# A change to a kernel

A Trainium2 kernel in Tile. Each change is traced through the code before it is run; then its result is given, and at the end why.

## The inputs

From the reference program:

~~~python
D_MODEL = 1024
BATCH = 1
SEQ = 1024
DEPTH = 2
HEAD_DIM = 64
A_Q_HEADS = 8
A_KV_HEADS = 2
A_GROUP = A_Q_HEADS // A_KV_HEADS
WINDOW = 128
BLOCK = 128
B_HEADS = 8
A_WIDTH = A_Q_HEADS * HEAD_DIM
A_KV_WIDTH = A_KV_HEADS * HEAD_DIM
B_WIDTH = B_HEADS * HEAD_DIM
ATTN_WIDTH = A_WIDTH + B_WIDTH
ATTN_SPLITS = (A_WIDTH, A_KV_WIDTH, A_KV_WIDTH, B_WIDTH, B_WIDTH, B_WIDTH, B_HEADS, ATTN_WIDTH)
ATTN_IN = sum(ATTN_SPLITS)
REL_BUCKETS = 32
REL_MAX_EXACT = 16
REL_MAX_DIST = 128
LRU_WIDTH = D_MODEL
LRU_BLOCKS = 8
LRU_BLOCK_W = LRU_WIDTH // LRU_BLOCKS
CONV_WIDTH = 4
LRU_C = 8.0
N_ATTN_LAYERS = (DEPTH + 1) // 2
N_LRU_LAYERS = DEPTH // 2
EPS = 1e-6
kernel_name = "hybrid_swa_fox_rglru_adaln"
_drawn_inputs = setup_inputs
def setup_inputs(seed: int = 0) -> dict:
    key = jax.random.key(seed)
    ks = jax.random.split(key, 22)
    nrm = lambda k, shape, s: jax.random.normal(k, shape, jnp.float32) * s
    a0 = jax.random.uniform(ks[19], (N_LRU_LAYERS, LRU_WIDTH), jnp.float32, 0.9, 0.999) ** (1.0 / LRU_C)
    return {
        "x": nrm(ks[0], (BATCH, SEQ, D_MODEL), 1.0),
        "c": nrm(ks[1], (BATCH, D_MODEL), 1.0),
        "rel_bias": nrm(ks[2], (REL_BUCKETS, A_Q_HEADS), 0.2),
        "norm_g": 1.0 + nrm(ks[3], (DEPTH, D_MODEL), 0.05),
        "ada_w": nrm(ks[4], (DEPTH, D_MODEL, 3 * D_MODEL), 0.3 * D_MODEL ** -0.5),
        "ada_b": nrm(ks[5], (DEPTH, 3 * D_MODEL), 0.02),
        "attn_w_in": nrm(ks[6], (N_ATTN_LAYERS, D_MODEL, ATTN_IN), D_MODEL ** -0.5),
        "attn_sinks": nrm(ks[7], (N_ATTN_LAYERS, A_Q_HEADS), 0.5),
        "attn_b_f": jax.random.uniform(ks[8], (N_ATTN_LAYERS, B_HEADS), jnp.float32, 1.0, 4.0),
        "attn_w_out": nrm(ks[9], (N_ATTN_LAYERS, ATTN_WIDTH, D_MODEL), ATTN_WIDTH ** -0.5),
        "lru_w_in": nrm(ks[10], (N_LRU_LAYERS, D_MODEL, 2 * LRU_WIDTH), D_MODEL ** -0.5),
        "lru_conv_w": nrm(ks[11], (N_LRU_LAYERS, CONV_WIDTH, LRU_WIDTH), CONV_WIDTH ** -0.5),
        "lru_conv_b": nrm(ks[12], (N_LRU_LAYERS, LRU_WIDTH), 0.02),
        "lru_w_a": nrm(ks[13], (N_LRU_LAYERS, LRU_BLOCKS, LRU_BLOCK_W, LRU_BLOCK_W), LRU_BLOCK_W ** -0.5),
        "lru_b_a": nrm(ks[14], (N_LRU_LAYERS, LRU_WIDTH), 0.02),
        "lru_w_x": nrm(ks[15], (N_LRU_LAYERS, LRU_BLOCKS, LRU_BLOCK_W, LRU_BLOCK_W), LRU_BLOCK_W ** -0.5),
        "lru_b_x": nrm(ks[16], (N_LRU_LAYERS, LRU_WIDTH), 0.02),
        "lru_lambda": jnp.log(a0) - jnp.log1p(-a0),
        "lru_w_out": nrm(ks[17], (N_LRU_LAYERS, LRU_WIDTH, D_MODEL), LRU_WIDTH ** -0.5),
        "final_g": 1.0 + nrm(ks[18], (D_MODEL,), 0.05),
    }
def setup_inputs(seed=0):
    import zlib
    import numpy as np
    out = dict(_drawn_inputs(seed))
    spreads = {}
    factors = {'rel_bias': 8.0,
     'norm_g': 7.075,
     'ada_b': 2.854,
     'attn_sinks': 200.0,
     'attn_b_f': 3.761,
     'lru_conv_b': 4.899,
     'lru_b_a': 42.905,
     'lru_b_x': 36.412}
    for name, (base, spread) in spreads.items():
        noise = np.random.default_rng([zlib.crc32(name.encode()), seed]).standard_normal(out[name].shape)
        drawn = base * np.exp(spread * noise) if base else spread * noise
        out[name] = __import__('jax').numpy.asarray(drawn.astype(out[name].dtype))
    for name, factor in factors.items():
        out[name] = (out[name] * factor).astype(out[name].dtype)
    return out
~~~

## The kernel

This version passes the check below. Parts that the changes do not touch are left out, as marked.

~~~python
import collections
import math
from contextlib import ExitStack, contextmanager
import numpy as np
import concourse.bass as bass
import concourse.tile as tile
from concourse import mybir
from concourse.masks import make_identity
from concourse._compat import with_exitstack
F32 = mybir.dt.float32
F32R = mybir.dt.float32r
AF = mybir.ActivationFunctionType
ALU = mybir.AluOpType
PSUM = bass.MemoryType.PSUM
WARM = 6
EARLY = 12
NS = 5
# ... lines 18 to 24 stand in the diff
KT = D // P
HALF = 512
NB = S // P
BIG = 3.0e38
EPS = 1e-6
C_C, C_G0, C_G1, C_FG = 0, 8, 16, 24
C_AB0, C_AB1 = 32, 56
C_CW, C_CB, C_BA, C_BX, C_LAM = 80, 112, 120, 128, 136
NCOL = 144
T_AK, T_AQ, T_GATE, T_BQ, T_BK, T_BV = 0, 1, 5, 13, 17, 21
def r32(ap):
    return ap.bitcast(F32)
# ... lines 37 to 59 left out
):
# ... lines 61 to 74 left out
    def paced(name):
        ordered.add(name)
        yield
        ordered.discard(name)
    act, dve, gp = Queue("act", nc.scalar), Queue("dve", nc.vector), Queue("gp", nc.gpsimd)
    pe, sync = Queue("pe", nc.tensor), Queue("sync", nc.sync)
    ALL = {"act", "dve", "gp", "pe", "sync"}
    def copy(out, in_, scale=1.0):
        act.activation(out, in_, AF.Copy, scale=scale)
    def mul(eng, out, a, b):
        eng.tensor_tensor(out=out, in0=a, in1=b, op=ALU.mult)
    def add(eng, out, a, b):
        eng.tensor_tensor(out=out, in0=a, in1=b, op=ALU.add)
    def sub(eng, out, a, b):
        eng.tensor_tensor(out=out, in0=a, in1=b, op=ALU.subtract)
    const = ctx.enter_context(tc.tile_pool(name="const", bufs=1))
    wp = ctx.enter_context(tc.tile_pool(name="wp", bufs=1))
    hl = ctx.enter_context(tc.tile_pool(name="hl", bufs=1))
# ... lines 93 to 97 left out
    def ps_mm(name):
        return psA.tile([P, 512], F32, tag="mm", name=name)
    def ps_s(name):
        return psB.tile([P, 512], F32, tag="s", name=name)
    def ps_t(name):
        return psX[0].tile([P, 512], F32, tag="t", name=name)
    def hl_tile(slot, name, dt=F32R):
        return hl.tile([P, KT, HALF], dt, tag=f"hl{slot}", name=name)
    def ps_o(name):
        return psA.tile([P, 512], F32, tag="o", name=name)
    ident = const.tile([P, P], F32, name="ident")
    make_identity(nc, ident)
    ones = const.tile([P, P], F32, name="ones")
    gp.memset(ones, 1.0)
    tiny = const.tile([P, 1], F32, name="tiny")
    gp.memset(tiny, 1e-30)
# ... lines 114 to 118 left out
    def log1p_exp_neg_abs(out, z, pool, shape, tag):
        n = [0]
        def t():
            n[0] += 1
            return pool.tile(shape, F32, tag=f"{tag}{n[0]}", name=f"{tag}{n[0]}", bufs=1)
        u, w, c, r, l = t(), t(), t(), t(), t()
        dve.tensor_scalar(out=u, in0=z, scalar1=-1.0, scalar2=None, op0=ALU.mult)
        dve.tensor_tensor(out=u, in0=u, in1=z, op=ALU.min)
        act.activation(u, u, AF.Exp)
        dve.tensor_scalar(out=w, in0=u, scalar1=1.0, scalar2=None, op0=ALU.add)
        dve.scalar_tensor_tensor(out=c, in0=w, scalar=-1.0, in1=u, op0=ALU.add, op1=ALU.subtract)
        dve.reciprocal(r, w)
        act.activation(l, w, AF.Ln)
        mul(dve, c, c, r)
        sub(dve, out, l, c)
    cact = const.tile([P, KT], F32, name="cact")
    ce = const.tile([P, KT], F32, name="ce")
    act.activation(ce, col[:, C_C : C_C + 8], AF.Exp, scale=-1.0)
    dve.tensor_scalar(out=ce, in0=ce, scalar1=1.0, scalar2=None, op0=ALU.add)
    dve.reciprocal(ce, ce)
    mul(dve, cact, ce, col[:, C_C : C_C + 8])
# ... lines 140 to 144 left out
    at = l0a.enter_context(tc.tile_pool(name="at", bufs=2, reuse_waits="tile"))
    NP = 4
    BUFS = {"P": NP, "Q": 4, "KH": 3, "KL": 4, "yr": 1}
    def t4(tag, name, dt=F32, bufs=None):
        bufs = bufs or BUFS[tag]
        return at.tile([P, 1024], dt, tag=tag, name=name, bufs=bufs)
    xh = []
    for h in range(2):
        t = gyp.tile([P, KT, HALF], F32, tag="gy", name=f"x_{h}")
        xh.append(t)
    mm = pe.matmul
    def tp(out, in_):
        pe.transpose(out, in_, ident)
    mod = const.tile([P, 2, 24], F32, name="mod")
    gsc = const.tile([P, 2, KT], F32, name="gsc")
    crow = const.tile([P, S], F32, name="crow")
    def mod_dot(t, row, lay, j, initial):
        dve.tensor_tensor_reduce(
            out=t, in0=t, in1=row, op0=ALU.mult, op1=ALU.add, scale=1.0, scalar=initial,
            accum_out=mod[:, lay, j : j + 1],
        )
    def mod_first(c, part):
        j = 8 * part + c
        mod_dot(parts[c][part], crow_ps, 0, j, col[:, C_AB0 + j : C_AB0 + j + 1])
        if part:
            g = col[:, C_G0 + c : C_G0 + c + 1]
            act.activation(gsc[:, 0, c : c + 1], mod[:, 0, j : j + 1], AF.Identity, bias=g, scale=g)
    def scale_of(lay, k0, k1):
        g0 = C_G0 + 8 * lay
        dve.scalar_tensor_tensor(
            out=gsc[:, lay, k0:k1], in0=mod[:, lay, 8 + k0 : 8 + k1], scalar=1.0, in1=col[:, g0 + k0 : g0 + k1],
# ... lines 176 to 190 stand in the diff
        y = pool.tile([P, 8], F32, tag="ny", name=f"ny_{name}", bufs=2)[:, : 2 * nt]
        dve.tensor_scalar(out=v, in0=psq[:, 0 : 2 * nt], scalar1=1.0 / D, scalar2=EPS, op0=ALU.mult, op1=ALU.add)
        act.activation(y, v, AF.Sqrt)
        dve.reciprocal(y, y)
        dve.scalar_tensor_tensor(out=t, in0=v, scalar=-0.5, in1=y, op0=ALU.mult, op1=ALU.mult)
        mul(dve, t, t, y)
        dve.scalar_tensor_tensor(out=v, in0=t, scalar=1.5, in1=y, op0=ALU.add, op1=ALU.mult)
        vb = pool.tile([P, nt, P], F32, tag=tags[0], name=f"vb_{name}", bufs=2)
        dve.tensor_copy(vb, v.rearrange("p (i two) -> p i two", two=2)[:, :, 0:1].to_broadcast([P, nt, P]))
        def spread():
            prs = (ps or ps_t)(f"rs_{name}")
            for i in range(nt):
                tp(prs[:, i * P : (i + 1) * P], vb[:, i])
            if ps:
                return prs
            rs = pool.tile([P, w], F32, tag=tags[1], name=f"rsb_{name}", bufs=2)
            copy(rs, prs[:, :w])
            return rs, prs
        return spread
    def modulate_in(h, k, prs):
# ... lines 211 to 228 stand in the diff
        return split_raw(load_w(src, shape, name), shape, name)
    def split_raw(raw, shape, name):
        hi = wp.tile(shape, F32R, tag="whi", name=f"whi_{name}", bufs=4)
        lo = wp.tile(shape, F32R, tag="wlo", name=f"wlo_{name}", bufs=4)
        split(raw, hi, lo)
        return hi, lo
    def load_tile(src, name):
        parts = [split_w(src[:, 4 * i : 4 * i + 4], [P, 4, P], f"{name}_{i}") for i in range(2)]
        return [(parts[k // 4][0][:, k % 4], parts[k // 4][1][:, k % 4]) for k in range(KT)]
    def load_raw(src, name):
        return [(load_w(src[:, 4 * i : 4 * i + 4], [P, 4, P], f"{name}_{i}"), f"{name}_{i}") for i in range(2)]
# ... lines 240 to 250 stand in the diff
        for h in range(2):
            ps = ps_mm(f"ps_{name}_{h}")
            gemm(ps, w, hh[h], hlo[h])
            use(h, ps)
    gy = [None, None]
    def use_gate(i, h, ps):
        sg = at.tile([P, HALF], F32, tag="pth", name=f"sg_{i}_{h}")
        act.activation(sg, ps, AF.Sigmoid)
        mul(dve, gy[h][:, i], ps, sg)
    wtags = iter(["KH"] * 3 + ["Q"] * 4 + ["KL"] * 2 + ["yr"])
# ... lines 261 to 265 left out
    def load_start(k):
        raws[k] = wp.tile([P, 4, P], F32, tag="whi", name=f"raws4_{k}", bufs=4)
# ... lines 268 to 276 left out
    def load_x(h):
        for k0, k1 in ((0, 2), (2, 4), (4, 6), (6, 7), (7, 8)):
            sync.dma_start(xh[h][:, k0:k1], xT[:, h, k0:k1])
    hl_ada = {}
    parts = {}
    def load_block(c):
        if c < 4:
            if c % 2 == 0:
                hl_ada[c // 2] = hl.tile([P, 2, 2, S], F32, tag=f"hl{2 + c // 2}", name=f"ada0_{c}")
            parts[c] = [hl_ada[c // 2][:, c % 2, i] for i in range(2)]
        elif c == 6:
            t = at.tile([P, 2, S], F32, tag="V", name=f"ada0_{c}")
            parts[c] = [t[:, i] for i in range(2)]
        else:
            parts[c] = [t4("KL" if c == 7 else "P", f"ada0_{c}_{i}") for i in range(2)]
        for i in (1, 0):
            sync.dma_start(parts[c][i], ada0[:, c, i])
        load_start(c)
    def squares(h):
        x = xh[h]
        t = at.tile([P, 4, HALF], F32, tag="V", name=f"sq_{h}")
        sq = [t[:, i] for i in range(4)]
        sq += [at.tile([P, HALF], F32, tag=t, name=f"sq_{t}_{h}_{i}") for t in ("pth", "ptl") for i in range(2)]
        for k in (0, 2, 4, 6, 7):
            act.activation(sq[k], x[:, k], AF.Square)
        for k in (1, 3):
            mul(dve, sq[k], x[:, k], x[:, k])
        add(dve if h else gp, sq[0], sq[0], sq[1])
        add(dve, sq[2], sq[2], sq[3])
        mul(dve, sq[5], x[:, 5], x[:, 5])
        for k in (4, 6):
            add(dve, sq[k], sq[k], sq[k + 1])
        return sq[0:KT:2]
# ... lines 310 to 313 left out
    vb8 = at.tile([P, KT, P], F32, tag="P", name="vb8", bufs=NP)
    gp.tensor_copy(vb8, cact.unsqueeze(2).to_broadcast([P, KT, P]))
    pw = ps_o("warm")
    def warm(n):
        for _ in range(n):
            mm(pw[:, :P], ones, ones, start=True, stop=True)
# ... lines 320 to 324 left out
    sq = squares(0)
    psq = norm_sums(sq, HALF, "n0_0", ps_s)
    mod_first(0, 1)
    warm(WARM)
    spread = rstd_of(psq, HALF, at, ("ptl", "pth"), "n0_0", ps_s)
    mod_first(0, 0)
    split_start(0)
    prs = spread()
    warm(WARM)
    modulate_in(0, 0, prs)
    sps = [(ps_mm, ps_o, ps_s)[i // 2](f"pst_{i}") for i in range(NS)]
# ... lines 336 to 341 left out
    ws, graw = [[]], {}
    for c in range(KT):
        if c + 1 < KT:
# ... lines 345 to 347 left out
            modulate_in(0, c + 1, prs)
        if c + 4 < KT:
            load_block(c + 4)
        if c == 3:
            graw[NS] = []
            for n in range(2):
                t = wp.tile([P, 4, P], F32, tag="wlo", name=f"raw_gate_{n}", bufs=4)
                sync.dma_start(t, gate_w(NS)[:, 4 * n : 4 * n + 4])
                graw[NS].append((t, f"gate_{NS}_{n}"))
            load_x(1)
            for i in range(NS + 1, KT):
                graw[i] = gate_raw(i)
        if c in (5, 6):
            ws[0] += half_of(graw[NS][c - 5])
        if c == 6:
            for i in range(2):
                copy(crow[:, i * HALF : (i + 1) * HALF], crow_ps[:, i * HALF : (i + 1) * HALF])
            sq = squares(1)
            add(dve, sq[2], sq[2], sq[3])
            add(dve, sq[0], sq[0], sq[1])
        for i in range(NS):
            for n, w in enumerate(start_w(i, c)):
                mm(sps[i], w, hh[0][:, c], start=(c == 0 and n == 0), stop=False)
        for i in range(NS):
            mm(sps[i], start_w(i, c)[0], hlo[0][:, c], start=False, stop=(c + 1 == KT))
    start.close()
    psX[0] = ctx.enter_context(tc.tile_pool(name="psT", bufs=2, space=PSUM))
    sync.dma_start(nsink, sinks.partition_broadcast(P))
    sync.dma_start(bfb, b_f.partition_broadcast(P))
    rbt = at.tile([32, 8], F32, tag="rbt", name="rbt", bufs=1)
    sync.dma_start(rbt, rel_bias)
    gy[0] = gyp.tile([P, KT, HALF], F32, tag="gy", name="gy_0")
    gy[1] = gyp.tile([P, KT, HALF], F32, tag="gy", name="gy_1")
    hh.append(hl_tile(2, "hh_1"))
# ... lines 382 to 426 stand in the diff
    units = collections.deque()
    for m in range(0, 32, 4):
        units += [(m, m + 1), (m + 2,), (m + 3,)] if m < 24 else [(m + i,) for i in range(4)]
    held = {1: 0, 2: 0}
    def fetch():
        while units and held[len(units[0])] < 3 - len(units[0]):
            u = units.popleft()
            n = len(u)
            held[n] += 1
            t = at.tile([P, 2, S], F32, tag="V", name=f"ada_{u[0]}") if n == 2 else t4("P", f"ada_{u[0]}").unsqueeze(1)
            sync.dma_start(t, ada[:, u[0] : u[0] + n])
            for i, m in enumerate(u):
                chunks[m] = t[:, i], n if i + 1 == n else 0
    def mod_steps(n):
        for _ in range(min(n, 32 - ndone[0])):
            m = ndone[0]
            lay, c0 = ((0, 16), (1, 0), (1, 8), (1, 16))[m // KT]
            j = c0 + m % KT
            t, n = chunks.pop(m)
            ab = C_AB0 + 24 * lay + j
            mod_dot(t, crow, lay, j, col[:, ab : ab + 1])
            ndone[0] += 1
            if n:
                held[n] -= 1
            fetch()
    NV = 264
    wvs, fraw = [], []
    def load_v(i):
        if i == 0:
            fraw.append(at.tile([P, KT, 8], F32, tag="sp5", name="wfr", bufs=1))
            sync.dma_start(fraw[0], wv[:, :, 128:136])
        return [load_w(wv[:, 4 * i : 4 * i + 4, c : c + P], [P, 4, P], f"wv_{i}_{c}") for c in (0, 136)]
    def split_v(i, raws):
        whi = at.tile([P, 4, NV], F32R, tag="KH", name=f"wvh_{i}", bufs=3)
        wlo = at.tile([P, 4, NV], F32R, tag="Q", name=f"wvl_{i}", bufs=4)
        split(fraw[0][:, 4 * i : 4 * i + 4], whi[:, :, 128:136], wlo[:, :, 128:136])
        for raw, c in zip(raws, (0, 136)):
            split(raw, whi[:, :, c : c + P], wlo[:, :, c : c + P])
        wvs.append((whi, wlo))
    fetch()
    oht = at.tile([32, 384], F32, tag="ptl", name="oht")
# ... lines 468 to 486 stand in the diff
            mm(pr[0:8, 0:384], rbt, oht, start=True, stop=True)
            add(dve, mrow, pr[0:8, 0:384], mrow)
            sync.dma_start(rd, mrow.unsqueeze(1).to_broadcast([8, RUN, 384]))
        if i == 2:
            rws = load_v(0)
        elif i == 4:
            split_v(0, rws)
# ... lines 494 to 499 stand in the diff
        return at.tile([P, NB, 2, P], F32R, tag="V", name=name, bufs=2)
    va, vb0 = vtile("va"), vtile("vb0")
    z = at.tile([P, NB, 8], F32, tag="fz", name="fz", bufs=1)
    for tb in range(NB):
        h, o = tb // 4, (tb % 4) * P
        ps = (ps_mm, ps_o)[tb % 2](f"ps_v_{tb}")
        for k in range(KT):
            whi, wlo = wvs[k // 4]
            for i, (a, b) in enumerate(((hh[h], whi), (hh[h], wlo), (hlo[h], whi))):
# ... lines 509 to 512 left out
        for v, c0 in ((va, 0), (vb0, 136)):
            src = ps[:, c0 : c0 + P].rearrange("p (h d) -> p h d", h=2)
            copy(v[:, tb, :, 0:64], src)
            sub(dve, v[:, tb, :, 64:128], src, r32(v[:, tb, :, 0:64]))
        add(dve, z[:, tb], ps[:, 128:136], bfb)
        mod_steps(1)
    mod_steps(2)
    lf = at.tile([P, NB, 8], F32, tag="lf", name="lf", bufs=1)
    log1p_exp_neg_abs(lf, z, at, [P, NB, 8], "sp")
    dve.scalar_tensor_tensor(out=lf, in0=z, scalar=0.0, in1=lf, op0=ALU.min, op1=ALU.subtract)
    gd = dram.tile([8, NB, S], F32, name="gd")
    def decay():
        t = t4("yr", "loc")
        loc = [t[32 * (n % 4) : 32 * (n % 4) + 8] for n in range(NB)]
        for q in range(2):
            pt = ps_t(f"lfT_{q}")
            for i in range(4):
                pe.transpose(pt[0:8, i * P : (i + 1) * P], lf[:, 4 * q + i], ident)
            for i in range(4):
                b = 4 * q + i
                dve.tensor_tensor_scan(
                    out=loc[b][:, b * P : (b + 1) * P], data0=ones[0:8], data1=pt[0:8, i * P : (i + 1) * P],
                    initial=0.0, op0=ALU.mult, op1=ALU.add,
                )
        for n in range(NB):
            if n:
                dve.tensor_scalar(
                    out=loc[n][:, : n * P], in0=loc[n - 1][:, : n * P], scalar1=loc[n - 1][:, n * P - 1 : n * P],
                    scalar2=None, op0=ALU.subtract,
                )
            sync.dma_start(gd[:, n, : (n + 1) * P], loc[n][:, : (n + 1) * P])
    bias = []
    for i in range(2):
# ... lines 546 to 551 left out
        bias.append(t)
    def use_q(q, name):
        def use(h, ps):
            o = slice(h * HALF, (h + 1) * HALF)
            for hd, (a, b) in enumerate(((0, 64), (64, 0))):
                copy(q[hd][a : a + 64, o], ps[a : a + 64], scale=-0.125)
                dve.scalar_tensor_tensor(
                    out=q[hd][b : b + 64, o], in0=ps[a : a + 64], scalar=-0.125,
                    in1=r32(q[hd][a : a + 64, o]), op0=ALU.mult, op1=ALU.subtract,
                )
        return use
    def use_k(kh, kl):
        def use(h, ps):
            o = slice(h * HALF, (h + 1) * HALF)
            for hd, (a, b) in enumerate(((0, 64), (64, 0))):
                copy(kh[hd][a : a + 64, o], ps[a : a + 64])
                lo = kl[hd][a : a + 64, o]
                sub(dve, lo, ps[a : a + 64], r32(kh[hd][a : a + 64, o]))
                if hd:
                    dve.tensor_copy(kh[hd][b : b + 64, o], r32(kh[hd][a : a + 64, o]))
                else:
                    copy(kh[hd][b : b + 64, o], ps[a : a + 64])
                gp.tensor_copy(kl[hd][b : b + 64, o], r32(lo))
# ... lines 575 to 577 left out
    def scores(ps, q, n, kh, kl, ks):
        nq = slice(n * P, (n + 1) * P)
        mm(ps, q[:, nq], kh[:, ks], start=True, stop=False)
        mm(ps, q[:, nq], kl[:, ks], start=False, stop=True)
    def split_t(pt, w, name):
        hi = at.tile([P, HALF], F32R, tag="pth", name=f"pth_{name}")
        lo = at.tile([P, HALF], F32R, tag="ptl", name=f"ptl_{name}")
        copy(hi[:, :w], pt[:, :w])
        sub(dve, lo[:, :w], pt[:, :w], r32(hi[:, :w]))
        return hi, lo
    def gather(o, y, hd, j):
        a, b = ((0, 64), (64, 0))[hd]
        tmp = at.tile([P, 2, P], F32, tag="tmp", name="tmp")
        copy(tmp[a : a + 64], o[b : b + 64])
        add(dve, y[a : a + 64, 2 * j : 2 * j + 2], o[a : a + 64], tmp[a : a + 64])
    def inverse(rs, j, name):
        rs = rs[:, 2 * j : 2 * j + 2]
        dve.reciprocal(rs, rs)
        rb = at.tile([P, 2, 2, 64], F32, tag="rb", name=f"rb_{name}")
        gp.tensor_copy(rb, rs.unsqueeze(3).to_broadcast([P, 2, 2, 64]))
        return rb
    def finish(y, rb, ti, j, name):
        h, off = (2 * j) // 4, (2 * j % 4) * P
        g = gy[h][:, ti, off : off + 256]
        pt = ps_t(f"rbT_{name}")
        for r in range(2):
            tp(pt[:, r * P : (r + 1) * P], rb[:, r].rearrange("p a b -> p (a b)"))
        mul(dve, g, pt[:, 0:256], g)
        mul(gp, g, g, y[:, 2 * j : 2 * j + 2].rearrange("p a b -> p (a b)"))
    def heads_out(name):
        y = t4("yr", f"y_{name}", bufs=1).rearrange("p (n q) -> p n q", n=NB)
        rs = at.tile([P, NB, 2], F32, tag="rs", name=f"rs_{name}")
        return y, rs
    def unit_a(p, j, q, kh, kl, out):
        kv = p // 2
        box = {}
        def score(r):
            y, rs = out()
            if r == 0:
                box["pr"] = t4("P", f"pA_{p}_{j}").rearrange("p (r h k) -> p r h k", r=2, h=2)
                box["sk"] = at.tile([P, 2, 2], F32, tag="sk", name=f"skA_{p}_{j}")
# ... lines 619 to 623 left out
            k0 = max(n - 1, 0) * P
# ... lines 625 to 654 left out
        def product(r):
            n = 2 * j + r
            f0 = 0 if n else 1
            if r == 0:
                box["o"] = ps_o(f"oA_{p}_{j}")
            o = box["o"]
            for i, src in enumerate(box[r]):
                for f in range(f0, 2):
                    mm(
# ... lines 664 to 671 left out
        def end():
            finish(out()[0], box["rb"], p, j, f"A_{p}_{j}")
        two = range(2)
        return {
# ... lines 676 to 678 left out
            "E": [(0.22, end)],
# ... lines 680 to 687 left out
    def unit_b(p, hd, j, src, out):
        hx = 2 * p + hd
        prs, box = [], {}
        def score(r, i):
            q, kh, kl, v = src()
            y, rs = out()
# ... lines 694 to 696 left out
            if i == 0:
                pr_ = t4("P", f"p{nm}")
                prs.append(pr_)
                sync.dma_start(pr_[:, :e], gd[hx, n, :e].partition_broadcast(P))
                gp.affine_select(
# ... lines 702 to 704 left out
                box["mn"] = at.tile([P, 2], F32, tag="mn", name=f"mn{nm}")
            pr_, mn = prs[r], box["mn"]
            a, b, bu = pieces(n)[i]
            ps = ps_s(f"s{nm}_{i}")
            scores(ps[:, : b - a], q[hd], n, kh[hd], kl[hd], slice(a, b))
            dve.tensor_tensor_reduce(
                out=pr_[:, a:bu], in0=ps[:, : bu - a], in1=pr_[:, a:bu], op0=ALU.add, op1=ALU.min,
                scale=1.0, scalar=BIG if i == 0 else mn[:, 0:1], accum_out=mn[:, i : i + 1],
            )
            if i == len(pieces(n)) - 1:
                act.activation(
                    pr_[:, :e], pr_[:, :e], AF.Exp, bias=mn[:, i : i + 1], scale=-1.0,
                    accum_out=rs[:, n, hd : hd + 1],
                )
                if hd and r:
                    box["rb"] = inverse(rs, j, f"B_{p}_{j}")
        def turn(mg):
            nm = f"B_{hx}_{j}_{mg}"
            pt = ps_t(f"pt{nm}")
            where, w = [], 0
            for m in (2 * mg, 2 * mg + 1):
                r0 = 1 if m == 2 * j + 1 else 0
                where.append((m, r0, w))
                for r in range(r0, 2):
                    tp(pt[:, w : w + P], prs[r][:, m * P : (m + 1) * P])
                    w += P
            box[mg] = (where, *split_t(pt, w, nm))
        def product(mg):
            v = src()[3]
            if mg == 0:
                box["o"] = ps_o(f"oB_{hx}_{j}")
            o = box["o"]
            where, hi, lo = box.pop(mg)
            for i, t in enumerate((hi, lo)):
                for m, r0, w0 in where:
                    mm(
# ... lines 741 to 745 left out
        def end():
            finish(out()[0], box["rb"], 4 + p, j, f"B_{p}_{j}")
        return {
            "S": [
                (2 * max(b - a, 128) / 2400, lambda r=r, i=i: score(r, i))
                for r in range(2) for i, (a, b, _) in enumerate(pieces(2 * j + r))
# ... lines 752 to 754 left out
            "E": [(0.22, end)] if hd else [],
            "P": 2,
        }
    def use_v(v, name):
        def use(h, ps):
            t = at.tile([P, HALF], F32, tag="tv", name=f"vt_{name}_{h}", bufs=1)
            copy(t, ps)
            def later():
                pt = ps_t(f"vT_{name}_{h}")
                for i in range(4):
                    tp(pt[:, i * P : (i + 1) * P], t[:, i * P : (i + 1) * P])
                for hd in range(2):
                    src = pt.rearrange("p (t h d) -> p t h d", t=4, h=2)[:, :, hd]
                    o = v[:, 4 * h : 4 * h + 4, hd]
                    copy(o[:, :, 0:64], src)
                    sub(dve, o[:, :, 64:128], src, r32(o[:, :, 0:64]))
# ... lines 771 to 777 stand in the diff
        for n, (_, ks, xs, use) in enumerate(jobs):
            if n + 1 < len(jobs):
                ws[n + 1] = jobs[n + 1][0]()
            else:
                ahead()
            w = ws.pop(n)
            for h, (xhi, xlo) in xs().items():
                ps = ps_mm(f"ps_fill_{h}")
                cnt = 0
                for k in ks:
                    whi, wlo = w[k]
                    for i, (a, b) in enumerate(((whi, xhi), (wlo, xhi), (whi, xlo))):
                        mm(ps, a, b[:, k], start=(k == ks[0] and i == 0), stop=(k == ks[-1] and i == 2))
# ... lines 791 to 796 stand in the diff
                    late.append(x)
    def both():
        return {h: (hh[h], hlo[h]) for h in range(2)}
    def lazy(make):
        got = []
        def get():
            if not got:
                got.append(make())
            return got[0]
        return get
    def job(ti, name, use):
        return (lazy(lambda: load_tile(wt[ti], name)), range(KT), both, use)
    kha = [t4("KH", f"kha_{i}", F32R) for i in range(2)]
    kla = [t4("KL", f"kla_{i}", F32R) for i in range(2)]
    def q_job(ti, name):
        q = lazy(lambda: qtiles(name))
        return q, job(ti, name, lambda h, ps: use_q(q(), name)(h, ps))
# ... lines 814 to 837 left out
    slots, first_slot = [], {}
# ... lines 839 to 841 left out
    due = collections.defaultdict(list)
    k = 0
    while ti_ < len(units) or any(x >= k for x in due):
        slot = list(due.pop(k, []))
        if ti_ < len(units) and ti_ in sdone and k > sdone[ti_] + GAP_T:
            u = units[ti_]
            if t_left is None:
# ... lines 849 to 858 left out
        if si < len(units):
            held = sum(u["P"] for n, u in enumerate(units[: si + 1]) if n not in tdone or tdone[n] + GAP_P >= k)
# ... lines 861 to 867 left out
        slots.append(slot)
        k += 1
    def weave(slots, gen, total, first=0):
        cost = [sum(c for c, _ in s) for s in slots]
        left = total - sum(next(gen) for _ in range(first))
        for i, slot in enumerate(slots):
            rest = sorted(cost[i:])
            level, acc = 0.0, 0.0
            for n, c in enumerate(rest):
# ... lines 877 to 883 left out
            for _, f in slot:
                f()
                budget[0] += part
                while budget[0] > 0 and gen is not None:
                    c = next(gen, None)
                    if c is None:
# ... lines 890 to 892 left out
        if gen is not None:
# ... lines 894 to 896 left out
    ordered.add("pe")
    def total(js):
        return sum(len(ks) * 3 * len(list(xs())) * MM for _, ks, xs, _ in js)
    for n, _ in enumerate(fill(jobs[0], jobs[1][0][0])):
        if n == 48:
            decay()
        elif n == 60:
# ... lines 904 to 912 left out
    def split_act(ti, h):
        if h == len(yh):
            yh.append(hl_tile(3 * h, f"yh_{h}"))
            if h:
                tags = ("Q", "Q", "KH", "KL")
                yl.append(Parts([t4(t, f"yl_1_{i}", F32R) for i, t in enumerate(tags)]))
            else:
                yl.append(hl_tile(1, "yl_0"))
        copy(yh[h][:, ti], gy[h][:, ti])
        sub(dve if ti % 2 else gp, yl[h][:, ti], gy[h][:, ti], r32(yh[h][:, ti]))
    def then_split(job):
        weights, ks, xs, use = job
# ... lines 925 to 932 stand in the diff
            out=xn, in0=ps, scalar=mod[:, lay, 16 + e : 17 + e], in1=xn, op0=ALU.mult, op1=ALU.add
        )
    x1, w7, wo = [], [], []
    def use_o0(e):
        def use(h, ps):
            residual(x1[0][:, e], ps, 0, e)
            with paced("act"):
                if e:
                    split_act(e - 1, 1)
            if e == 4:
                w7.append(at.tile([P, 2, KT, P], F32R, tag="V", name="w7"))
                for i in range(2):
                    es = slice(4 * i, 4 * i + 4)
                    raw = at.tile([P, 4, P], F32, tag="tv", name=f"w7raw_{i}", bufs=1)
                    sync.dma_start(raw, wo0.rearrange("e p k c -> p e k c")[:, es, KT - 1])
                    split(raw, w7[0][:, 0, es], w7[0][:, 1, es])
# ... lines 949 to 957 left out
    for i in range(7):
        weave(slots[cuts[i] : cuts[i + 1]], fill(jobs[i + 1], jobs[i + 2][0][0]), total(jobs[i + 1]), 0 if i else FIRST)
    def square_sum(sqa, xn, e, pool, name, tag="sq"):
        if e == 0:
            act.activation(sqa, xn, AF.Square)
        else:
            sq = pool.tile([P, xn.shape[-1]], F32, tag=tag, name=f"sq_{name}_{e}", bufs=2)
            act.activation(sq, xn, AF.Square)
            add(dve, sqa, sqa, sq)
    x1.append(hl_tile(2, "x1_0", F32))
    for e in range(KT):
        sync.dma_start(x1[0][:, e], xT[:, 0, e])
    split_act(KT - 2, 0)
# ... lines 971 to 973 left out
    weave(slots[cuts[7] :], fill(o0, lambda: load_o0c(0)), total(o0))
    split_act(KT - 1, 0)
    x1d = dram.tile([P, 2, KT, HALF], F32, name="x1d")
    x1.append(Parts([t4("P", f"x1_1_{i}") for i in range(4)]))
    h1h, h1l = [], []
    sqt = [t4("KH", f"sqs_{i}").rearrange("p (h s) -> p h s", h=2) for i in range(2)]
    sqa, sq7 = ([t[:, h] for h in range(2)] for t in sqt)
    def end_o0(h, e, ps):
        x = x1[h][:, e]
        residual(x, ps, 0, e)
        sync.dma_start(x1d[:, h, e], x)
        if h == 0 or e + 1 < KT:
            square_sum(sqa[h], x, e, at, f"o0_{h}", "pth")
        else:
            act.activation(sq7[h], x, AF.Square)
    class Chain:
# ... lines 990 to 1009 stand in the diff
        turn[0] += 1
        return (ps_mm, ps_o)[turn[0] % 2](name)
    def products_of(ps, w, xhi, xlo, parts):
        for k in range(KT):
            gemm(ps, w, xhi, xlo, [k], first=(k == 0), last=(k == KT - 1))
            if k in parts:
                parts[k]()
    def o0b(e):
        ps = (ps_s, ps_t)[e % 2](f"ps_o0b_{e}")
        gemm(ps, {KT - 1: (w7[0][:, 0, e], w7[0][:, 1, e])}, yh[0], yl[0], range(KT - 1, KT))
        end_o0(0, e, ps)
    def both_o0b():
        o0b(KT - 2)
        split_act(KT - 1, 1)
        o0b(KT - 1)
    for e in range(KT):
        sync.dma_start(x1[1][:, e], xT[:, 1, e])
        load_o0c(e + 1)
        parts = {}
        if e == 0:
# ... lines 1030 to 1036 stand in the diff
    w01 = [load_tile(wl[0], "lx_0")]
    ps01 = []
    def proj1(ti, name, h, w, ps=None, parts={}):
        ps = ps or ps_1(f"ps_{name}_{h}")
# ... lines 1041 to 1047 stand in the diff
    l0.close()
    l1 = ctx.enter_context(ExitStack())
    y1p = ctx.enter_context(tc.tile_pool(name="y1p", bufs=1, reuse_waits="tile"))
    rp = l1.enter_context(tc.tile_pool(name="rp", bufs=1, reuse_waits="tile"))
    sp = const.tile([P, KT], F32, name="sp")
    lam = col[:, C_LAM : C_LAM + 8]
    log1p_exp_neg_abs(sp, lam, rp, [P, KT], "lm")
    nl = rp.tile([P, KT], F32, tag="nl", name="nl")
    dve.tensor_scalar(out=nl, in0=lam, scalar1=-1.0, scalar2=0.0, op0=ALU.mult, op1=ALU.max)
    add(dve, sp, sp, nl)
    nsp = const.tile([P, KT], F32, name="nsp")
    dve.tensor_scalar(out=nsp, in0=sp, scalar1=-8.0, scalar2=None, op0=ALU.mult)
    dve.tensor_scalar(out=sp, in0=sp, scalar1=8.0, scalar2=None, op0=ALU.mult)
# ... lines 1061 to 1065 left out
    jobs_l = collections.deque(jobs_l)
    ready = collections.deque()
    def next_weights():
        if jobs_l:
            ready.append(load_tile(wl[jobs_l[0][0]], jobs_l[0][1]))
            jobs_l.popleft()
    def proj_l(name, use):
        next_weights()
        w = ready.popleft()
        for h in range(2):
            use(h, proj1(0, name, h, w))
# ... lines 1077 to 1079 left out
    def use_x(c):
        xr = xrs[c] = rt("xr", c, w=S + 3, bufs=2)
        xc = xcs[c] = rt("xc", c, bufs=2)
        gp.memset(xr[:, 0:3], 0.0)
        def use(h, ps):
            o = h * HALF
            copy(xr[:, 3 + o : 3 + o + HALF], ps)
            act.activation(
                xc[:, o : o + HALF], ps, AF.Identity, bias=col[:, C_CB + c : C_CB + c + 1],
                scale=col[:, C_CW + 24 + c : C_CW + 25 + c],
# ... lines 1090 to 1092 left out
    def load_r(c):
        wrs[c] = {}
        for src, t in ((wa, "r"), (wx, "i")):
            raw = rt("wr", c, w=P, bufs=2)
            sync.dma_start(raw, src[:, c])
            wrs[c][t] = rt("wrh", c, F32R, w=P, bufs=2), rt("wrl", c, F32R, w=P, bufs=2)
            copy(wrs[c][t][0], raw)
            sub(dve, wrs[c][t][1], raw, r32(wrs[c][t][0]))
    def recurrence(c):
        xr, xc = xrs[c], xcs[c]
        for j in range(3):
            dve.scalar_tensor_tensor(
                out=xc, in0=xr[:, j : j + S], scalar=col[:, C_CW + 8 * j + c : C_CW + 8 * j + c + 1], in1=xc,
                op0=ALU.mult, op1=ALU.add,
# ... lines 1107 to 1109 left out
        sub(dve, xcl, xc, r32(xch))
        ri = []
        for src, cb, t in ((wa, C_BA, "r"), (wx, C_BX, "i")):
            whi, wlo = wrs[c][t]
            o = rt(t, c)
            for h in range(2):
                hs = slice(h * HALF, (h + 1) * HALF)
                ps = (ps_s if t == "r" else ps_t)(f"ps{t}_{c}_{h}")
                for i, (a, b) in enumerate(((whi, xch), (wlo, xch), (whi, xcl))):
                    pe.matmul(ps, a, b[:, hs], start=(i == 0), stop=(i == 2))
                act.activation(o[:, hs], ps, AF.Sigmoid, bias=col[:, cb + c : cb + c + 1])
# ... lines 1121 to 1123 left out
        act.activation(th, r, AF.Tanh, scale=sp[:, c : c + 1])
        act.activation(a_, r, AF.Exp, scale=nsp[:, c : c + 1])
        mul(dve, a2, a_, a_)
        dve.scalar_tensor_tensor(out=th, in0=a2, scalar=1.0, in1=th, op0=ALU.add, op1=ALU.mult)
        act.activation(th, th, AF.Sqrt, bias=tiny)
        mul(gp, i_, i_, xc)
        mul(dve, i_, i_, th)
        hs_ = hss[c] = rt("hs", c, bufs=2)
        dve.tensor_tensor_scan(out=hs_, data0=a_, data1=i_, initial=0.0, op0=ALU.mult, op1=ALU.add)
    def use_g(c):
        def use(h, ps):
            hs = slice(h * HALF, (h + 1) * HALF)
            sg = rp.tile([P, HALF], F32, tag="sg", name=f"sg_r{c}_{h}", bufs=2)
            act.activation(sg, ps, AF.Sigmoid)
            mul(dve, sg, ps, sg)
            mul(gp, sg, sg, hss[c][:, hs])
            copy(y1h[:, c, hs], sg)
            sub(gp, y1l[:, c, hs], sg, r32(y1h[:, c, hs]))
        return use
    for c in range(2):
        use = use_x(c)
        use(0, ps01[c])
        use(1, proj1(c, f"lx_{c}", 1, w01[c]))
# ... lines 1147 to 1156 left out
    xp = ctx.enter_context(tc.tile_pool(name="xp1", bufs=2, reuse_waits="tile"))
    wout = []
    for t0, tw in ((0, 512), (512, 256), (768, 256)):
        h, o = t0 // HALF, t0 % HALF
        ts = slice(t0, t0 + tw)
        xn = xp.tile([P, KT, tw], F32, tag="xn", name=f"x2_{t0}")
        sqa = xp.tile([P, tw], F32, tag="sqa", name=f"sqa2_{t0}")
        late_ = []
        for e in range(KT):
            if t0 == 0:
                if e % 4 == 1:
                    wr = [hl.tile([P, 4, KT, P], F32R, tag=f"hl{e // 4 * 2 + i}", name=f"wo1_{e}_{i}") for i in range(2)]
# ... lines 1169 to 1172 left out
                else:
                    for c in range(2):
                        raw = load_w(wo1[e][:, 4 * c : 4 * c + 4], [P, 4, P], f"wo1_{e}_{c}")
# ... lines 1176 to 1179 left out
            last = KT - 1 if t0 == 0 and e < AHEAD else KT
# ... lines 1181 to 1193 left out
            sqs.append(xp.tile([P, tw], F32, tag="sq", name=f"sq7_{t0}", bufs=2))
# ... lines 1195 to 1197 left out
        spread = rstd_of(norm_sums(sqs, tw, f"n2_{t0}"), tw, xp, ("vb", "rsb"), f"n2_{t0}")
        rs, prs = spread()
# ... lines 1200 to 1265 left out
~~~

## The check

Each version is built for the chip and then run in the instruction-level simulator with its race detector on. The run must end, and the outputs must be finite and agree with the reference within bounds. A version can fail by a data race, a semaphore race, a deadlock, NaN or inf, wrong values, a read of memory that it has not written, or a refusal by the build. The simulator fills memory that was never written with NaN and refuses most reads of bytes that still belong to an earlier tile. Tile gives a tile its slot at its first write; tiles of one tag take their slots in the order in which the code first writes them, while other ready work may be reordered; a deadlock over slots is found when the kernel is built.

## Change 1, to the kernel above

~~~diff
--- before.py
+++ after.py
@@ -18,7 +18,7 @@
 FIRST = 18
 AHEAD = 3
 RUN = 32
-AT_S, AT_E = 3, 7
+AT_S = 5
 P = 128
 S = 1024
 D = 1024
@@ -176,15 +176,19 @@
             op0=ALU.add, op1=ALU.mult,
         )
     def norm_sums(sq, w, name, ps=None):
+        psq, steps = sum_steps(sq, w, name, ps)
+        for f in steps:
+            f()
+        return psq
+    def sum_steps(sq, w, name, ps=None):
         psq = (ps or ps_t)(f"psq_{name}")
         sq = sq if isinstance(sq, list) else [sq]
-        for n, t in enumerate(sq):
-            for i in range(w // P):
-                mm(
-                    psq[:, 2 * i : 2 * i + 2], t[:, i * P : (i + 1) * P], ones[:, 0:2],
-                    start=(n == 0 and i == 0), stop=(n + 1 == len(sq) and i + 1 == w // P),
-                )
-        return psq
+        def step(n, i):
+            mm(
+                psq[:, 2 * i : 2 * i + 2], sq[n][:, i * P : (i + 1) * P], ones[:, 0:2],
+                start=(n == 0 and i == 0), stop=(n + 1 == len(sq) and i + 1 == w // P),
+            )
+        return psq, [lambda n=n, i=i: step(n, i) for n in range(len(sq)) for i in range(w // P)]
     def rstd_of(psq, w, pool, tags, name, ps=None):
         nt = w // P
         v, t = (psq[:, i * P : i * P + 2 * nt] for i in (1, 2))
@@ -211,18 +215,13 @@
         x, b = xh[h][:, k], mod[:, 0, k : k + 1]
         dve.scalar_tensor_tensor(out=x, in0=prs, scalar=gsc[:, 0, k : k + 1], in1=x, op0=ALU.mult, op1=ALU.mult)
         act.activation(hh[h][:, k], x, AF.Identity, bias=b)
-        if h == 0 and k == 0:
-            dve.scalar_tensor_tensor(
-                out=hlo[h][:, k], in0=x, scalar=b, in1=r32(hh[h][:, k]), op0=ALU.add, op1=ALU.subtract
-            )
-        else:
-            act.activation(x, x, AF.Identity, bias=b)
-            sub(gp, hlo[h][:, k], x, r32(hh[h][:, k]))
+        act.activation(x, x, AF.Identity, bias=b)
+        sub(gp, hlo[h][:, k], x, r32(hh[h][:, k]))
     def split(raw, hi, lo):
         copy(hi, raw)
         sub(gp, lo, raw, r32(hi))
     def load_w(src, shape, name):
-        raw = wp.tile(shape, F32, tag="raw", name=f"raw_{name}", bufs=2)
+        raw = wp.tile(shape, F32, tag="raw", name=f"raw_{name}", bufs=3)
         sync.dma_start(raw, src)
         return raw
     def split_w(src, shape, name):
@@ -240,11 +239,14 @@
     def half_of(raw):
         hi, lo = split_raw(raw[0], [P, 4, P], raw[1])
         return [(hi[:, k], lo[:, k]) for k in range(4)]
+    pending = collections.deque()
     def gemm(ps, w, xhi, xlo, ks=range(KT), first=True, last=True):
         for k in ks:
             whi, wlo = w[k]
             for i, (a, b) in enumerate(((whi, xhi), (wlo, xhi), (whi, xlo))):
                 mm(ps, a, b[:, k], start=(first and k == ks[0] and i == 0), stop=(last and k == ks[-1] and i == 2))
+                if pending:
+                    pending.popleft()()
     hh, hlo = [hl_tile(0, "hh_0")], [hl_tile(1, "hlo_0")]
     def proj(ti, name, use):
         w = load_tile(wt[ti], name)
@@ -382,45 +384,28 @@
     hlo.append(hl_tile(3, "hlo_1"))
     def gate_first(i):
         use_gate(i, 0, sps[i])
-    def first(k, x=None, hi=None, rs_=None, lay=0):
-        x, hi, r = (xh[1], hh[1], rs) if x is None else (x, hi, rs_)
-        b = [mod[:, lay, k + i : k + i + 1] for i in range(2)]
-        g = [gsc[:, lay, k + i : k + i + 1] for i in range(2)]
-        dve.scalar_tensor_tensor(out=x[:, k], in0=r, scalar=g[0], in1=x[:, k], op0=ALU.mult, op1=ALU.mult)
-        act.activation(hi[:, k], x[:, k], AF.Identity, bias=b[0])
-        mul(gp, x[:, k + 1], x[:, k + 1], r)
-        act.activation(x[:, k + 1], x[:, k + 1], AF.Identity, bias=b[1], scale=g[1])
-        copy(hi[:, k + 1], x[:, k + 1])
-    def second(k, x=None, hi=None, lo=None, lay=0):
-        x, hi, lo = (xh[1], hh[1], hlo[1]) if x is None else (x, hi, lo)
-        dve.scalar_tensor_tensor(
-            out=lo[:, k], in0=x[:, k], scalar=mod[:, lay, k : k + 1], in1=r32(hi[:, k]),
-            op0=ALU.add, op1=ALU.subtract,
-        )
-        sub(dve, lo[:, k + 1], x[:, k + 1], r32(hi[:, k + 1]))
     ws.append(half_of(graw[NS + 1][0]) + half_of(graw[NS + 1][1]))
     kl7 = [t4("KL", f"ws7_{i}", F32R).rearrange("p (k e) -> p k e", k=KT) for i in range(2)]
     for i, (raw, _) in enumerate(graw[NS + 2]):
         split(raw, *(t[:, 4 * i : 4 * i + 4] for t in kl7))
     ws.append([(kl7[0][:, k], kl7[1][:, k]) for k in range(KT)])
     sps.append(ps_s(f"pst_{NS}"))
-    gemm(sps[NS], ws[0], hh[0], hlo[0], range(6), last=False)
-    psq = norm_sums([sq[2], sq[0]], HALF, "n0_1")
+    gemm(sps[NS], ws[0], hh[0], hlo[0])
+    sps.append(ps_t(f"pst_{NS + 1}"))
+    gemm(sps[NS + 1], ws[1], hh[0], hlo[0], range(3), last=False)
+    psq, steps = sum_steps([sq[2], sq[0]], HALF, "n0_1")
+    pending.extend(steps)
+    gemm(sps[NS + 1], ws[1], hh[0], hlo[0], range(3, KT), first=False)
     spread = rstd_of(psq, HALF, at, ("ptl", "pth"), "n0_1", ps_t)
-    gemm(sps[NS], ws[0], hh[0], hlo[0], range(6, KT), first=False)
     for i in range(3):
         gate_first(i)
-    sps.append(ps_t(f"pst_{NS + 1}"))
-    gemm(sps[NS + 1], ws[1], hh[0], hlo[0], range(3), last=False)
+    sps.append(ps_mm(f"pst_{KT - 1}"))
+    gemm(sps[KT - 1], ws[2], hh[0], hlo[0], range(2), last=False)
     prs = spread()
-    gemm(sps[NS + 1], ws[1], hh[0], hlo[0], range(3, KT), first=False)
-    sps.append(ps_mm(f"pst_{KT - 1}"))
-    gemm(sps[KT - 1], ws[2], hh[0], hlo[0])
+    gemm(sps[KT - 1], ws[2], hh[0], hlo[0], range(2, KT), first=False)
     for k in range(KT):
         modulate_in(1, k, prs)
-        if k in (3, 5, 7):
-            gate_first((3 + k) // 2)
-    for i in (6, 7):
+    for i in range(3, KT):
         gate_first(i)
     dve.tensor_scalar(out=nsink, in0=nsink, scalar1=-1.0, scalar2=None, op0=ALU.mult)
     chunks, ndone = {}, [0]
@@ -468,19 +453,21 @@
     sync.dma_start(oht, onehot)
     mrow = at.tile([8, 384], F32, tag="ptl", name="mrow")
     sync.dma_start(mrow, maskrow)
-    sps = [ps_s("pst1_0"), ps_o("pst1_1")]
+    banks = (ps_mm, ps_o, ps_o, ps_s, ps_mm, ps_o, ps_s, ps_s)
+    sps = [banks[i](f"pst1_{i}") for i in range(2)]
     for k in range(KT):
         for i in range(2):
             gemm(sps[i], {k: start_w(i, k)}, hh[1], hlo[1], [k], first=(k == 0), last=(k == KT - 1))
-    mod_steps(3)
+    mod_steps(5)
     rd = dram.tile([8, RUN, 384], F32, name="rd")
     for i in range(KT):
         if i < 2:
             ps = sps[i]
         else:
-            ps = (ps_mm, ps_o)[i % 2](f"pst1_{i}")
+            ps = banks[i](f"pst1_{i}")
             gemm(ps, ws[i - NS] if i >= NS else {k: start_w(i, k) for k in range(KT)}, hh[1], hlo[1])
-            mod_steps(3 + (i == 7))
+            if i < 7:
+                mod_steps(3)
         use_gate(i, 1, ps)
         if i == 3:
             pr = ps_t("relrow")
@@ -494,6 +481,8 @@
             rws = load_v(1)
         elif i == 5:
             split_v(1, rws)
+        elif i == 7:
+            mod_steps(2)
     ordered.clear()
     ordered.add("pe")
     def vtile(name):
@@ -771,7 +760,7 @@
             return later
         return use
     MM = 512 / 2400
-    late = []
+    late, drip = [], collections.deque()
     def fill(jobs, ahead=lambda: None):
         jobs = list(jobs)
         ws = {0: jobs[0][0]()}
@@ -791,6 +780,8 @@
                         cnt += 1
                         if late and cnt == 9:
                             late.pop()()
+                        if drip and cnt % 4 == 0:
+                            drip.popleft()()
                         yield MM
                 x = use(h, ps)
                 if x:
@@ -925,8 +916,7 @@
         def use_and_split(h, ps):
             use(h, ps)
             if h == 0:
-                for ti in range(KT - 2):
-                    split_act(ti, 0)
+                drip.extend(lambda ti=ti: split_act(ti, 0) for ti in range(KT - 2))
         return weights, ks, xs, use_and_split
     def residual(xn, ps, lay, e):
         dve.scalar_tensor_tensor(
@@ -990,20 +980,35 @@
         def __init__(self, h, slots):
             self.h, self.slots = h, slots
         def sums(self):
-            self.spread = rstd_of(
-                norm_sums([sqa[self.h], sq7[self.h]][: 1 + self.h], HALF, f"n1_{self.h}"), HALF, at, ("ptl", "pth"), f"n1_{self.h}"
-            )
+            h = self.h
+            self.psq, steps = sum_steps([sqa[h], sq7[h]][: 1 + h], HALF, f"n1_{h}")
+            pending.extend(steps)
+            pending.append(self.root)
+        def root(self):
+            self.back = rstd_of(self.psq, HALF, at, ("ptl", "pth"), f"n1_{self.h}", ps_t)
+        def spread(self):
+            self.prs = self.back()
+            self.hi, self.lo = (hl_tile(self.slots[i], f"h1{'hl'[i]}_{self.h}") for i in range(2))
+            h1h.append(self.hi)
+            h1l.append(self.lo)
+        def pair(self, k0):
+            for k in (k0, k0 + 1):
+                x, hi, lo = (t[:, k] for t in (x1[self.h], self.hi, self.lo))
+                b = mod[:, 1, k : k + 1]
+                y = ps_s(f"xs_{self.h}_{k}") if k == k0 else x
+                dve.scalar_tensor_tensor(
+                    out=y, in0=self.prs, scalar=gsc[:, 1, k : k + 1], in1=x, op0=ALU.mult, op1=ALU.mult
+                )
+                act.activation(hi, y, AF.Identity, bias=b)
+                if k == k0:
+                    dve.scalar_tensor_tensor(out=lo, in0=y, scalar=b, in1=r32(hi), op0=ALU.add, op1=ALU.subtract)
+                else:
+                    act.activation(x, x, AF.Identity, bias=b)
+                    sub(gp, lo, x, r32(hi))
         def end(self):
-            r = self.spread()[0]
-            h, x = self.h, x1[self.h]
-            hi, lo = (hl_tile(self.slots[i], f"h1{'hl'[i]}_{h}") for i in range(2))
-            for k in range(0, KT + 2, 2):
-                if k < KT:
-                    first(k, x, hi, r, 1)
-                if k:
-                    second(k - 2, x, hi, lo, 1)
-            h1h.append(hi)
-            h1l.append(lo)
+            self.spread()
+            for k in range(0, KT, 2):
+                self.pair(k)
     chains = [Chain(0, (0, 1)), Chain(1, (2, 3))]
     turn = [0]
     def ps_1(name):
@@ -1030,7 +1035,11 @@
             parts = {k: lambda k=k: o0b(k) for k in range(KT - 2)}
             parts[KT - 2] = both_o0b
         elif e == 1:
-            parts = {AT_S: chains[0].sums, AT_E: chains[0].end}
+            parts = {AT_S: chains[0].sums}
+        elif e == 2:
+            parts = {0: chains[0].spread, 2: lambda: chains[0].pair(0), 6: lambda: chains[0].pair(2)}
+        elif e == 3:
+            parts = {2: lambda: chains[0].pair(4), 6: lambda: chains[0].pair(6)}
         ps = ps_1(f"ps_o0c_{e}")
         products_of(ps, wo[e], yh[1], yl[1], parts)
         end_o0(1, e, ps)
@@ -1041,7 +1050,7 @@
         products_of(ps, w, h1h[h], h1l[h], parts)
         return ps
     w01.append(load_tile(wl[1], "lx_1"))
-    ps01.append(proj1(0, "lx_0", 0, w01[0], parts={AT_S: chains[1].sums, AT_E: chains[1].end}))
+    ps01.append(proj1(0, "lx_0", 0, w01[0], parts={3: chains[1].sums, 6: chains[1].end}))
     ps01.append(proj1(1, "lx_1", 0, w01[1]))
     ordered.clear()
     l0a.close()
~~~

### Trace

1. The diff, hunk by hunk.
- `AT_S, AT_E = 3, 7` becomes `AT_S = 5`.
- `norm_sums` is built on `sum_steps`, which returns `psq` and a list of matmul closures.
- `modulate_in` loses its h=0, k=0 branch.
- Tag `raw` in `wp` goes from 2 to 3 buffers.
- `gemm` pops one entry of `pending` after each matmul.
- The second half's start is reordered over tags `mm`, `o`, `s` and `t`; `first` and `second` go.
- `banks` names the PSUM tags of `pst1_*`; the `mod_steps` counts shift.
- `drip` spreads the `split_act(ti, 0)` calls through `fill`.
- `Chain` becomes `sums`, `root`, `spread`, `pair` and `end`, with `y` in `ps_s`.
- The parts at e = 1, 2, 3 and in `lx_0` change.

2. `sum_steps`: the lambdas bind n and i as defaults, n outer and i inner, as in the old loop. With w=512 and two sources there are 8 steps. `start` is set only at (0,0) and `stop` only at (1,3). `psq` is a tile of its own, so it has a bank of its own. The Trainium skill, PSUM page, says that `first_mm` clears bits over the whole bank and quadrants it writes and only that bank. Interleaving with a `gemm` into another bank therefore leaves both sums intact.

3. `modulate_in(0, 0)`: x = prs·g·x, then hi = x+b, then x = x+b in place on ScalarE, then `sub(gp, ...)` over three SBUF operands. GpSimd touches no PSUM here. The values equal the old expression up to rounding.

4. Space: one more [P, 4, P] fp32 buffer is 4·128·4 = 2048 bytes per partition. The visible large tags are hl 64 KiB, gy 32 KiB if it has two buffers, at about 94 KiB, wp 22 KiB after the change and const about 6 KiB. The pool line of `gyp` and the `bias` tiles are left out, so the total cannot be formed. This stays an open risk that no printed line settles.

5. Is `pending` empty before `rstd_of` reads `psq` at n0_1? The next call is `gemm(sps[NS + 1], ..., range(3, KT), first=False)`: 5·3 = 15 matmuls against 8 steps. The last step is popped after matmul 8, before `rstd_of` is issued. `sq[2]` sits in tag `pth` and `sq[0]` in `V`; the new `pth` tiles of `gate_first` are written after these reads in code order.

6. Could tag `t` deadlock? It has bufs=2. First writes now run sps[6], psq, then prs. When prs wants a slot, sps[6] is live until `gate_first(6)`, but psq ends with the `vb` copy. Tile allocates from a free pool, so prs takes psq's slot. The old order was psq, sps[6], prs, also served by psq's release. No cycle follows.

7. Other tags at the start. sps[7] in `mm` needs sps[0] freed, and `gate_first(0)` is issued before it. `gate_first` for 3 to 7 now follows all of `modulate_in(1, k)`, which needs prs only, and prs was issued earlier on TensorE. gy_0 needs xh[0], whose last reader is `modulate_in(0, 7)`. gy_1 is first written in `use_gate(0, 1, ...)`, after xh[1] is done.

8. `banks`, by hand:
- pst1_0 in `mm` takes the place of sps[1] beside sps[7].
- pst1_1 in `o` follows `gate_first(2)`.
- pst1_2 in `o` uses the slot of sps[3], freed by `gate_first(3)`, or that of pst1_1.
- pst1_3 in `s` follows sps[4] or sps[5].
- pst1_4 is `mm`, pst1_5 is `o`, and pst1_6 and pst1_7 are `s`.

Each release is a `use_gate` or `gate_first` issued before the TensorE write that needs it.

9. `mod_steps`: before, 3 + 6·3 + 1 = 22. After, 5 for the start, 5·3 for i=2..6 and 2 at i=7, also 22. With 8 + 2 more the count reaches 32. Is chunk 4 there for `mod_steps(5)`? `fetch` first loads (0,1), 2 and 3. Popping m=1 returns `held[2]` to 0 and loads (4,5). It is there, and V then holds at most one `ada` pair.

10. `drip`: h=0's `use` queues six closures, ti 0 to 5. With the `job()` form, ks is range(8), so h=1 has 24 matmuls and cnt%4==0 falls at 4, 8, 12, 16, 20 and 24: six pops. The queue ends empty with that job. yh_0 takes hl0 after hh_0's last read in the h=0 pass, as before, and gy is read later than before, so no producer is overtaken. Which job `then_split` wraps is left out. `split_act(KT - 2, 0)` and the `o0` fill follow those weaves.

11. Chain 0: `sums` runs after k=5 of e=1. `[sqa[0]]` gives 4 steps plus `root`, 5 entries. k=6 and k=7 give 6 matmuls, so `root` has run by the end of e=1. `spread` at e=2, k=0 therefore finds `self.back`. `sqa[0]` was completed by `both_o0b` in e=0. hl0 and hl1 held yh_0 and yl_0, last read by `o0b` in e=0. Pairs 0, 2, 4 and 6 run at e=2 and e=3, covering all eight k.

12. Chain 1: is `self.back` set when `end` runs? `sums` comes after k=3: 8 steps plus `root` is 9 entries. k=4, 5 and 6 give exactly 9 matmuls. `root` is popped after the third matmul of k=6, and `parts[6]` comes after that `gemm` returns. The margin is zero, but the order holds. hl2 held x1_0, finished by chain 0's pair(6) at e=3. hl3 held yh_1, read last at e=7. `h1h[1]` is appended after `h1h[0]`.

13. `pair` operands: the first op has in0=prs in PSUM and in1=x in SBUF. The Trainium skill's PSUM page allows a VectorE instruction one tensor input from PSUM. `y` is fp32 in its own `s` bank, written by VectorE, read by ScalarE for hi, then read by VectorE for lo, which needs hi. So ScalarE and VectorE are kept apart on that bank. For odd k, x is in SBUF and GpSimd reads only SBUF. For even k, lo = y+b−hi; for odd k, x already carries b. Both are right. x1d's store of x1 precedes the in-place write in the code, and Tile tracks that write after read.

14. `prs` of chain 0 occupies one `t` slot from e=2 to e=3. `o0b` with its `ps_t` tiles is finished, and chain 1's psq comes at `lx_0`. No third live tile exists in `t`, and `s` holds only the `y` tiles.

15. Weighing: no step found a fault. The tightest new access is `self.back` in `spread` for chain 1, closed by the nine pops over k=4 to 6. What remains is the 2 KiB growth and the omitted wrapping of `then_split`. The forecast is that the version passes.

Verdict before the run: it passes the check (chance of passing: 77 in 100).

### Result

The version passed the check. It also gave the right result on a Trainium2 chip.

## Why change 1 passed

A near version read memory that it had not written, or went out of bounds:

~~~text
RuntimeError: Attempt to read data for sbuf tensor mod_105 (id: 17) accessed memory that's uninitialized
~~~

From that version to this one:

~~~diff
--- before.py
+++ after.py
@@ -459,5 +459,5 @@
         for i in range(2):
             gemm(sps[i], {k: start_w(i, k)}, hh[1], hlo[1], [k], first=(k == 0), last=(k == KT - 1))
-    mod_steps(3)
+    mod_steps(5)
     rd = dram.tile([8, RUN, 384], F32, name="rd")
     for i in range(KT):
~~~

The easiest place to break is the count of `mod_steps`, since Python fixes at build time which columns of `mod` get written. Layer 0's shift and scale columns come from `mod_first`; the other 32 come from `mod_steps`.

The new code runs `mod_steps(5)`, then 3 for each of i = 2 to 6 (15), then `mod_steps(2)` at i = 7: 22. The V loop adds 8 and `mod_steps(2)` adds 2, giving 32. The old code reached the same 22 by 3 + 6·3 + 1.

The near version had `mod_steps(3)` there, so it stopped at 30. Steps m = 30 and 31 were never issued: lay 1, j = 16 + 6 and 16 + 7, so `mod[:, 1, 22]` and `mod[:, 1, 23]` had no writer. Its message names `mod_105` as uninitialized. The reader is likely layer 1's `residual`, through `mod[:, lay, 16 + e : 17 + e]` at e = 6 or 7; that call is in left-out lines and the message names no instruction.

The deciding rule comes from the code's own counts, and the message confirms it: every column read must have a step issued for it. Tile orders accesses that exist; it cannot supply a missing write.

The trace in hindsight. The forecast was right. Step 9 decided it: it counted 22 before and after and carried the total to 32. It did not say that a shortfall would leave the last gate columns of layer 1 unwritten, and the last step named `self.back` as the tightest access instead. That access is also sound: nine entries against nine matmuls over k = 4 to 6.

Step 4 left the space total open, and step 10 left open which job `then_split` wraps, both for left-out lines. The result settles both for this build and run: the space sufficed and the outputs were right.

To carry over. When a change moves or resizes calls that drain a fixed list of steps, sum the counts over every call site to the required total, and name which columns the last steps write and who reads them.
